# A change to a kernel

A Trainium2 kernel in Tile. Each change is traced through the code before it is run; then its result is given, and at the end why.

## The inputs

From the reference program:

~~~python
D_MODEL = 2048
BATCH = 1
SEQ = 256
DEPTH = 2
CHUNK = 64
Q_BLOCK = 128
HEAD_DIM = 128
EPS = 1e-6
A_HEADS = 6
A_DIM = A_HEADS * HEAD_DIM
B_HEADS = 6
B_Q_LORA = 512
B_KV_LORA = 256
B_NOPE = 128
B_ROPE = 64
B_V = 128
B_DIM = B_HEADS * B_V
ROPE_THETA = 10000.0
C_HEADS = 4
C_QK = 64
C_V = 2 * C_QK
C_DIM = C_HEADS * C_V
REL_BUCKETS = 32
REL_MAX_DIST = 128
D_MIX = A_DIM + B_DIM + C_DIM
IN_SIZES = (A_DIM, A_DIM, A_DIM, A_HEADS, A_DIM,
            B_Q_LORA, B_KV_LORA, B_ROPE, B_DIM,
            2 * C_HEADS * C_QK, 2 * C_HEADS * C_QK, C_DIM, C_DIM)
IN_OFFSETS = tuple(int(v) for v in np.cumsum(IN_SIZES)[:-1])
N_IN = int(sum(IN_SIZES))
kernel_name = "hybrid_fox_mla_diff_stream_encoder"
_drawn_inputs = setup_inputs
def setup_inputs(seed: int = 0) -> dict:
    key = jax.random.key(seed)
    ks = jax.random.split(key, 20)
    nrm = lambda k, shape, s: jax.random.normal(k, shape, jnp.float32) * s
    return {
        "x": nrm(ks[0], (BATCH, SEQ, D_MODEL), 1.0),
        "norm_g": 1.0 + nrm(ks[1], (DEPTH, D_MODEL), 0.02),
        "w_in": nrm(ks[2], (DEPTH, D_MODEL, N_IN), D_MODEL ** -0.5),
        "b_forget": jax.random.uniform(ks[3], (DEPTH, A_HEADS), jnp.float32, 1.0, 4.0),
        "mla_q_norm_g": 1.0 + nrm(ks[4], (DEPTH, B_Q_LORA), 0.02),
        "w_uq": nrm(ks[5], (DEPTH, B_Q_LORA, B_HEADS * (B_NOPE + B_ROPE)), B_Q_LORA ** -0.5),
        "mla_kv_norm_g": 1.0 + nrm(ks[6], (DEPTH, B_KV_LORA), 0.02),
        "w_ukv": nrm(ks[7], (DEPTH, B_KV_LORA, B_HEADS * (B_NOPE + B_V)), B_KV_LORA ** -0.5),
        "lambda_q1": nrm(ks[8], (DEPTH, C_QK), 0.1),
        "lambda_k1": nrm(ks[9], (DEPTH, C_QK), 0.1),
        "lambda_q2": nrm(ks[10], (DEPTH, C_QK), 0.1),
        "lambda_k2": nrm(ks[11], (DEPTH, C_QK), 0.1),
        "diff_subln_g": 1.0 + nrm(ks[12], (DEPTH, C_V), 0.02),
        "rel_bias": nrm(ks[13], (REL_BUCKETS, C_HEADS), 0.5),
        "w_out": nrm(ks[14], (DEPTH, D_MIX, D_MODEL), D_MIX ** -0.5),
        "final_norm_g": 1.0 + nrm(ks[15], (D_MODEL,), 0.02),
    }
def setup_inputs(seed=0):
    import zlib
    import numpy as np
    out = dict(_drawn_inputs(seed))
    spreads = {}
    factors = {'norm_g': 3.759,
     'mla_q_norm_g': 8.0,
     'mla_kv_norm_g': 8.0,
     'lambda_q1': 5.182,
     'lambda_k1': 2.682,
     'lambda_q2': 3.393,
     'lambda_k2': 4.754,
     'diff_subln_g': 8.0,
     'final_norm_g': 2.745}
    for name, (base, spread) in spreads.items():
        noise = np.random.default_rng([zlib.crc32(name.encode()), seed]).standard_normal(out[name].shape)
        drawn = base * np.exp(spread * noise) if base else spread * noise
        out[name] = __import__('jax').numpy.asarray(drawn.astype(out[name].dtype))
    for name, factor in factors.items():
        out[name] = (out[name] * factor).astype(out[name].dtype)
    return out
~~~

## The kernel

This version passes the check below.

~~~python
import math
from contextlib import ExitStack
import numpy as np
import concourse.bass as bass
import concourse.tile as tile
from concourse import mybir
from concourse._compat import with_exitstack
F32 = mybir.dt.float32
F32R = mybir.dt.float32r
I32 = mybir.dt.int32
AF = mybir.ActivationFunctionType
ALU = mybir.AluOpType
P = 128
D = 2048
S = 256
L = 2
KC = D // P
EPS = 1e-6
NA, NB, NC = 6, 6, 4
QL, KVL, ROPE = 512, 256, 64
SCALE_A = 1.0 / math.sqrt(128)
SCALE_B = 1.0 / math.sqrt(192)
SCALE_C = 1.0 / math.sqrt(64)
BIG = 1.0e30
FLT_BIG = 3.0e38
LAM_INIT = [0.8 - 0.6 * math.exp(-0.3 * l) for l in range(L)]
OFF = {}
_o = 0
for _n, _s in (("aq", 768), ("ak", 768), ("av", 768), ("af", 6), ("ag", 768), ("cq", QL), ("ckv", KVL),
               ("kr", ROPE), ("bg", 768), ("dq", 512), ("dk", 512), ("dv", 512), ("dg", 512)):
    OFF[_n] = _o
    _o += _s
NAT = {"n0": 384 + 6 + ROPE, "n1": 384, "n2": 512}
def layer_slots():
    t = ["n0"]
    t += [f"cq{i}" for i in range(4)] + [f"ckv{i}" for i in range(2)]
    for h in range(3):
        t += [f"aq{h}", f"ak{h}", f"ag{h}"]
    t += ["n1"]
    for h in range(3, 6):
        t += [f"aq{h}", f"ak{h}"] + ([f"ag{h}"] if h < 5 else ["n2", "ag5", "uqr"])
    for h in range(4):
        t += [f"dq{h}", f"dk{h}"] + ([f"dg{h}"] if h < 1 else [])
    for h in range(6):
        t += [f"uqk{h}"] + ([f"uv{h}"] if h % 2 == 0 else []) + [f"bg{h}"]
    t += ["dg1", "dg2", "dg3"]
    t += [f"wo{i}" for i in range(KC)]
    return t
def parts_of(name):
    if name in NAT:
        return [2 * NAT[name]] * 8
    if name == "uqr":
        return [2 * 384] * 2
    if name.startswith("uqk"):
        return [768]
    if name.startswith("uv"):
        return [512]
    return [1024] * 2
SLOTS = [(l, n) for l in range(L) for n in layer_slots()]
PARTS = []
_off = 0
for _l, _n in SLOTS:
    for _w in parts_of(_n):
        PARTS.append((_off, _w))
        _off += P * _w
WTOT = _off
MAXW = max(w for _, w in PARTS)
MIXED = [("a", h) for h in range(6)] + [("d", 0)] + [("b", h) for h in range(4)] + [
    ("d", 1), ("d", 2), ("b", 4), ("b", 5), ("d", 3)]
BLK = ((0, slice(0, 128)), (1, slice(128, 384)))
G0, GF, GQ, GKV, GS, NCOL = 0, 32, 48, 56, 60, 62
CMA, CMB, CID, CTR, CCO, CSI, NCST = 0, 128, 384, 512, 768, 896, 1024
@with_exitstack
def trunk(ctx: ExitStack, tc: tile.TileContext, xT, ws, cols, rows, relw, csts, oneh, out):
    nc = tc.nc
    PSUM = bass.MemoryType.PSUM
    const = ctx.enter_context(tc.tile_pool(name="const", bufs=1))
    wp = ctx.enter_context(tc.tile_pool(name="wp", bufs=1))
    ap_ = ctx.enter_context(tc.tile_pool(name="act", bufs=1))
    tp = ctx.enter_context(tc.tile_pool(name="tmp", bufs=2))
    dr = ctx.enter_context(tc.tile_pool(name="dr", bufs=1, space=bass.MemoryType.DRAM))
    pj = ctx.enter_context(tc.tile_pool(name="pj", bufs=3, space=PSUM))
    pss = ctx.enter_context(tc.tile_pool(name="pss", bufs=2, space=PSUM))
    pst = ctx.enter_context(tc.tile_pool(name="pst", bufs=1, space=PSUM))
    pso = ctx.enter_context(tc.tile_pool(name="pso", bufs=1, space=PSUM))
    psm = ctx.enter_context(tc.tile_pool(name="psm", bufs=1, space=PSUM))
    ctx.enter_context(tc.manual_schedule())
    V, A, G, T = nc.vector, nc.scalar, nc.gpsimd, nc.tensor
    RB, HB = 4, 5
    raw_t, half_t = {}, {}
    st = {"load": 0, "split": 0}
    def load_to(r):
        while st["load"] <= min(r, len(PARTS) - 1):
            i = st["load"]
            off, w = PARTS[i]
            t = wp.tile([P, MAXW], F32, tag="raw", name=f"raw{i}", bufs=RB)
            src = ws[off:off + P * w].rearrange("(p f) -> p f", p=P)
            n = 2 if i == 0 else 1
            for j in range(n):
                if i < 8:
                    load_start(i, j, n)
                c = slice(j * w // n, (j + 1) * w // n)
                nc.sync.dma_start(out=t[:, c], in_=src[:, c])
            raw_t[i] = t
            st["load"] += 1
    def split_to(j):
        while st["split"] <= min(j, len(PARTS) - 1):
            i = st["split"]
            w = PARTS[i][1]
            load_to(i)
            hi = wp.tile([P, MAXW], F32R, tag="whi", name=f"whi{i}", bufs=HB)
            lo = wp.tile([P, MAXW], F32R, tag="wlo", name=f"wlo{i}", bufs=HB)
            src = raw_t.pop(i)[:, :w]
            n = 2 if i == 0 else 1
            for j in range(n):
                if i < 8:
                    split_start(i, j, n)
                c = slice(j * w // n, (j + 1) * w // n)
                A.activation(hi[:, c], src[:, c], AF.Copy)
                V.tensor_tensor(out=lo[:, c], in0=src[:, c], in1=hi[:, c].bitcast(F32), op=ALU.subtract)
            half_t[i] = (hi, lo)
            load_to(i + RB)
            st["split"] += 1
    x0 = []
    def load_start(i, j, n):
        if i % 2 == 0 and j == 0:
            x0.append(ap_.tile([P, 4, S], F32, tag="v", name=f"x0_{i // 2}", bufs=3))
        c = slice(2 * (i % 2) + j, 2 * (i % 2) + j + 2 // n)
        nc.sync.dma_start(out=x0[-1][:, c, :], in_=xT[i // 2].rearrange("p (c t) -> p c t", c=4)[:, c, :])
    def split_start(i, j, n):
        for c in range(2 * i + j, 2 * i + j + 2 // n):
            xc = x0[i // 2][:, c % 4, :]
            X_now.chunk_hi(c, xc)
            X_now.chunk_lo(c, xc)
            X_now.square(c, xc, G, c % 2 == 1)
        if i == 3:
            G.dma_start(out=cst, in_=csts)
            G.dma_start(out=rowt, in_=rows[:, :2 * NA].to_broadcast([P, 2 * NA]))
        elif i == 7:
            G.dma_start(out=relt, in_=relw)
            G.dma_start(out=onet, in_=oneh)
    clock = [0]
    tasks = []
    def later(dt, fn):
        tasks.append((clock[0] + dt, fn))
    def tick(most=3):
        clock[0] += 1
        done = 0
        i = 0
        while i < len(tasks) and done < most:
            if tasks[i][0] <= clock[0]:
                fn = tasks.pop(i)[1]
                fn()
                done += 1
            else:
                i += 1
    nexth = [0]
    def take():
        j = nexth[0]
        nexth[0] += 1
        split_to(j)
        return half_t.pop(j)
    def after():
        split_to(nexth[0] - 1 + HB - 1)
        tick()
    colt = const.tile([P, NCOL], F32, name="colt")
    cst = const.tile([P, NCST], F32, name="cst")
    rowt = const.tile([P, 2 * NA], F32, name="rowt")
    relt = const.tile([32, NC], F32, name="relt")
    onet = ap_.tile([32, 512], F32, tag="rb", name="onet")
    lamc = const.tile([P, L], F32, name="lamc")
    A.dma_start(out=colt, in_=cols)
    epst = const.tile([P, 1], F32, name="epst")
    V.memset(epst, EPS)
    warm = tp.tile([P, 1], F32, tag="nm0", name="warm")
    V.memset(warm, 0.0)
    A.activation(warm, warm, AF.Exp)
    maskA, maskB = cst[:, CMA:CMA + 128], cst[:, CMB:CMB + 256]
    ident, tri = cst[:, CID:CID + P], cst[:, CTR:CTR + 256]
    ones = cst[:, CTR + 128:CTR + 256]
    one = cst[:, CTR + 128:CTR + 129]
    cosF = cst[:, CCO:CCO + 128].rearrange("p (q e) -> p q e", q=2)
    sinF = cst[:, CSI:CSI + 128].rearrange("p (q e) -> p q e", q=2)
    x1d = dr.tile([KC // 4, P, 1024], F32, name="x1d")
    cumd = dr.tile([NA, S], F32, name="cumd")
    reld = dr.tile([NC, P, 512], F32, name="reld")
    def load_x(l, g, eng):
        t = ap_.tile([P, 4, S], F32, tag="v", name=f"xg{l}_{g}", bufs=3)
        src = xT[g] if l == 0 else x1d[g]
        eng.dma_start(out=t, in_=src.rearrange("p (c t) -> p c t", c=4))
        return t
    def newton(y, u, v):
        V.scalar_tensor_tensor(out=u, in0=y, scalar=-0.5, in1=y, op0=ALU.mult, op1=ALU.mult)
        V.tensor_tensor(out=u, in0=u, in1=v, op=ALU.mult)
        V.scalar_tensor_tensor(out=y, in0=u, scalar=1.5, in1=y, op0=ALU.add, op1=ALU.mult)
    def rsqrt(v, n, name, eng=V):
        y = tp.tile([P, n], F32, tag="rsy", name=f"y_{name}")
        u = tp.tile([P, n], F32, tag="rsu", name=f"u_{name}")
        V.tensor_scalar(out=y.bitcast(I32), in0=v.bitcast(I32), scalar1=-0.5, scalar2=1597463007.0,
                        op0=ALU.mult, op1=ALU.add)
        for _ in range(3 if eng is V else 0):
            newton(y, u, v)
        for _ in range(0 if eng is V else 3):
            eng.tensor_tensor(out=u, in0=y, in1=y, op=ALU.mult)
            eng.tensor_tensor(out=u, in0=u, in1=v, op=ALU.mult)
            eng.tensor_scalar(out=u, in0=u, scalar1=-0.5, scalar2=1.5, op0=ALU.mult, op1=ALU.add)
            eng.tensor_tensor(out=y, in0=y, in1=u, op=ALU.mult)
        return y
    class X:
        def __init__(self, l):
            self.l = l
            self.h = ap_.tile([P, KC, 2, S], F32R, tag="h", name=f"h{l}")
            self.sq = ap_.tile([P, S], F32, tag="sqx", name=f"sqx{l}")
        def square(self, c, xc, eng, act=False):
            if c == 0:
                eng.tensor_tensor(out=self.sq, in0=xc, in1=xc, op=ALU.mult)
            else:
                t = tp.tile([P, S], F32, tag="sqt", name=f"sqt{self.l}_{c}")
                if act:
                    A.activation(t, xc, AF.Square)
                else:
                    eng.tensor_tensor(out=t, in0=xc, in1=xc, op=ALU.mult)
                eng.tensor_tensor(out=self.sq, in0=self.sq, in1=t, op=ALU.add)
        def chunk_hi(self, c, xc):
            A.activation(self.h[:, c, 0, :], xc, AF.Copy, scale=self.g(c))
        def chunk_lo(self, c, xc):
            V.scalar_tensor_tensor(out=self.h[:, c, 1, :], in0=xc, scalar=self.g(c),
                                   in1=self.h[:, c, 0, :].bitcast(F32), op0=ALU.mult, op1=ALU.subtract)
        def g(self, c):
            return colt[:, G0 + 16 * self.l + c:G0 + 16 * self.l + c + 1]
    def sums(dst, sq):
        for q in range(2):
            T.matmul(dst[:, q:q + 1], lhsT=sq[:, q * P:(q + 1) * P], rhs=one, start=True, stop=True)
    def spread(dst, col):
        n = col.shape[1]
        for q in range(n):
            T.matmul(dst[:, q * P:(q + 1) * P], lhsT=col[:, q:q + 1].to_broadcast([P, P]), rhs=ident,
                     start=True, stop=True)
    X_now = X(0)
    load_to(RB - 1)
    def rel_task():
        p = psm.tile([P, 512], F32, tag="psm", name="ps_rel")
        T.matmul(p[:NC, :], lhsT=relt, rhs=onet, start=True, stop=True)
        t = ap_.tile([NC, 512], F32, tag="v", name="relrow", bufs=3)
        A.activation(t, p[:NC, :], AF.Copy, scale=-1.0)
        G.dma_start(out=reld, in_=t.unsqueeze(1).to_broadcast([NC, P, 512]))
    def lam_task():
        lamt = ap_.tile([P, 2 * 4 * 64], F32, tag="v", name="lamt", bufs=3)
        G.dma_start(out=lamt, in_=rows[:, 2 * NA:].to_broadcast([P, 2 * 4 * 64]))
        later(4, lambda: lam_go(lamt))
    def lam_go(lamt):
        lv = lamt.rearrange("p (l k e) -> p l k e", l=L, k=4)
        for l in range(L):
            pr = tp.tile([P, 2, 64], F32, tag="junk", name=f"lampr{l}", bufs=1)
            V.tensor_tensor(out=pr[:, 0, :], in0=lv[:, l, 0, :], in1=lv[:, l, 1, :], op=ALU.mult)
            V.tensor_tensor(out=pr[:, 1, :], in0=lv[:, l, 2, :], in1=lv[:, l, 3, :], op=ALU.mult)
            sm = tp.tile([P, 2], F32, tag="lamsm", name=f"lamsm{l}", bufs=1)
            V.reduce_sum(out=sm, in_=pr, axis=mybir.AxisListType.X)
            A.activation(sm, sm, AF.Exp)
            V.tensor_tensor(out=lamc[:, l:l + 1], in0=sm[:, 0:1], in1=sm[:, 1:2], op=ALU.subtract)
            V.tensor_scalar(out=lamc[:, l:l + 1], in0=lamc[:, l:l + 1], scalar1=LAM_INIT[l], scalar2=None,
                            op0=ALU.add)
    class Layer:
        def __init__(self, l, x):
            self.l, self.x = l, x
            self.n = f"L{l}"
            self.m = ap_.tile([P, KC, 2, S], F32R, tag="m2", name=f"m{l}")
            self.mixed = set()
            self.v, self.qk, self.bias, self.sg, self.ct = {}, {}, {}, {}, {}
        def stat(self):
            p = psm.tile([P, 512], F32, tag="psm", name=f"ps_st{self.n}")
            sums(p, self.x.sq)
            v = tp.tile([P, 2], F32, tag="rsv", name=f"v_x{self.n}")
            V.tensor_scalar(out=v, in0=p[:, 0:2], scalar1=1.0 / D, scalar2=EPS, op0=ALU.mult, op1=ALU.add)
            y = rsqrt(v, 2, f"x{self.n}")
            self.rs = ap_.tile([P, 2], F32, tag="rs", name=f"rs{self.n}")
            V.tensor_copy(out=self.rs, in_=y)
            self.rsb = ap_.tile([P, S], F32, tag="rsb", name=f"rsb{self.n}")
            def go():
                p2 = psm.tile([P, 512], F32, tag="psm", name=f"ps_sp{self.n}")
                spread(p2, self.rs)
                V.tensor_copy(out=self.rsb, in_=p2[:, :S])
            return go
        def feat(self, ps, k0, n, hi, lo, wcol, src, wide=True):
            act, kc = src
            for i in range(n):
                k = k0 + i
                w = slice(wcol + i * P, wcol + (i + 1) * P)
                first, last = k == 0, k == kc - 1
                if wide:
                    T.matmul(ps, lhsT=hi[:, w], rhs=act[:, k, :, :].rearrange("p s t -> p (s t)"), start=first,
                             stop=False)
                    T.matmul(ps[:, S:], lhsT=lo[:, w], rhs=act[:, k, 0, :], start=False, stop=last)
                else:
                    T.matmul(ps, lhsT=hi[:, w], rhs=act[:, k, 0, :], start=first, stop=False)
                    T.matmul(ps, lhsT=hi[:, w], rhs=act[:, k, 1, :], start=False, stop=False)
                    T.matmul(ps, lhsT=lo[:, w], rhs=act[:, k, 0, :], start=False, stop=last)
        def natural(self, pq, k0, n, hi, lo, width, src):
            act, kc = src
            for i in range(n):
                k = k0 + i
                w = slice(i * width, (i + 1) * width)
                for q in pq:
                    t = slice(q * P, (q + 1) * P)
                    T.matmul(pq[q][:, :width], lhsT=act[:, k, 0, t], rhs=hi[:, w], start=(k == 0), stop=False)
                    T.matmul(pq[q][:, :width], lhsT=act[:, k, 0, t], rhs=lo[:, w], start=False, stop=False)
                    T.matmul(pq[q][:, :width], lhsT=act[:, k, 1, t], rhs=hi[:, w], start=False, stop=(k == kc - 1))
        def run(self, name):
            src = (self.x.h, KC)
            if name in NAT:
                w = NAT[name]
                pool, tag = (pss, "pss") if name == "n0" else (pj, "pj")
                pq = {q: pool.tile([P, 512], F32, tag=tag, name=f"pj{self.n}{name}_{q}") for q in range(2)}
                for j in range(8):
                    hi, lo = take()
                    self.natural(pq, 2 * j, 2, hi, lo, w, src)
                    after()
                if name == "n0":
                    later(4, lambda: self.post_n0(pq))
                else:
                    getattr(self, "post_" + name)(pq)
            elif name == "uqr":
                pq = {q: pj.tile([P, 512], F32, tag="pj", name=f"pj{self.n}{name}_{q}") for q in range(2)}
                for j in range(2):
                    hi, lo = take()
                    self.natural(pq, 2 * j, 2, hi, lo, 384, self.cqs)
                    after()
                self.post_uqr(pq)
            elif name.startswith("uqk"):
                h = int(name[3:])
                hi, lo = take()
                ps = pj.tile([P, 512], F32, tag="pj", name=f"pj{self.n}uq{h}")
                self.feat(ps[:, :S], 0, 4, hi, lo, 0, self.cqs, False)
                self.feat(ps[:, S:], 0, 2, hi, lo, 512, self.ckvs, False)
                after()
                self.qk["b", h] = qk = ap_.tile([P, 2 * S], F32, tag="qk", name=f"qk{self.n}b{h}", bufs=2)
                V.tensor_tensor(out=qk, in0=ps, in1=self.rb, op=ALU.mult)
                later(1, lambda: self.split("b", h, 2))
            elif name.startswith("uv"):
                h = int(name[2:])
                hi, lo = take()
                ps = pj.tile([P, 512], F32, tag="pj", name=f"pj{self.n}uv{h}")
                for q in range(2):
                    self.natural({q: ps[:, q * S:(q + 1) * S]}, 0, 2, hi, lo, 2 * P, self.ckvs)
                after()
                t = ap_.tile([P, 2, 2 * P], F32, tag="v", name=f"v{self.n}b{h}", bufs=3)
                for q in range(2):
                    A.activation(t[:, q, :], ps[:, q * S:(q + 1) * S], AF.Copy, scale=self.rkv[:, q:q + 1])
                self.v["b", h], self.v["b", h + 1] = (t, 0), (t, 1)
            else:
                ps = pj.tile([P, 512], F32, tag="pj", name=f"pj{self.n}{name}")
                wo = name.startswith("wo")
                if wo:
                    src = (self.m, KC)
                wide = (self.l, name) != (L - 1, f"wo{KC - 1}")
                for j in range(2):
                    while wo and not self.mixed.issuperset(range(8 * j + 8)):
                        tick(4)
                    hi, lo = take()
                    self.feat(ps if wide else ps[:, :S], 8 * j, 8, hi, lo, 0, src, wide)
                    after()
                kind = name.rstrip("0123456789")
                getattr(self, "post_" + kind)(int(name[len(kind):]), ps)
        def whole(self, ps):
            t = tp.tile([P, S], F32, tag="half", name=f"t{self.n}{ps.name}")
            A.activation(t, ps[:, S:], AF.Copy)
            V.tensor_tensor(out=t, in0=ps[:, :S], in1=t, op=ALU.add)
            return t
        def post_v(self, pq, grp, h0, n, rs):
            t = ap_.tile([P, 2, n * P], F32, tag="v", name=f"v{self.n}{grp}{h0}", bufs=3)
            for q in range(2):
                A.activation(t[:, q, :], pq[q][:, :n * P], AF.Copy, scale=rs[:, q:q + 1])
            for i in range(n):
                self.v[grp, h0 + i] = (t, i)
        def post_n0(self, pq):
            n, l = self.n, self.l
            z = tp.tile([P, 2, NA], F32, tag="fz", name=f"fz{n}", bufs=1)
            for q in range(2):
                V.scalar_tensor_tensor(out=z[:, q, :], in0=pq[q][:, 384:390], scalar=self.rs[:, q:q + 1],
                                       in1=rowt[:, NA * l:NA * (l + 1)], op0=ALU.mult, op1=ALU.add)
            kx = tp.tile([P, 2, ROPE], F32, tag="gt", name=f"kx{n}", bufs=1)
            self.post_v(pq, "a", 0, 3, self.rs)
            for q in range(2):
                A.activation(kx[:, q, :], pq[q][:, 390:454], AF.Copy, scale=self.rs[:, q:q + 1])
            e = tp.tile([P, 2, NA], F32, tag="fe", name=f"fe{n}", bufs=1)
            lf = tp.tile([P, 2, NA], F32, tag="lf", name=f"lf{n}", bufs=1)
            V.scalar_tensor_tensor(out=e, in0=z, scalar=-1.0, in1=z, op0=ALU.mult, op1=ALU.max)
            def logs():
                A.activation(e, e, AF.Exp, scale=-1.0)
                A.activation(e, e, AF.Ln, bias=1.0)
                later(1, lambda: V.scalar_tensor_tensor(out=lf, in0=z, scalar=0.0, in1=e, op0=ALU.min,
                                                        op1=ALU.subtract))
                later(3, cums)
            kp = tp.tile([P, 2, 192], F32, tag="qb", name=f"kp{n}", bufs=1)
            G.memset(kp, 0.0)
            b = tp.tile([P, 2, ROPE], F32, tag="junk", name=f"kb{n}", bufs=1)
            G.tensor_tensor(out=b[:, :, 0:32], in0=kx[:, :, 32:64], in1=sinF[:, :, 0:32], op=ALU.mult)
            G.tensor_tensor(out=b[:, :, 32:64], in0=kx[:, :, 0:32], in1=sinF[:, :, 32:64], op=ALU.mult)
            G.tensor_tensor(out=kx, in0=kx, in1=cosF, op=ALU.mult)
            G.tensor_tensor(out=kp[:, :, 64:128], in0=kx, in1=b, op=ALU.add)
            def cums():
                p = psm.tile([P, 512], F32, tag="psm", name=f"ps_cum{n}")
                T.matmul(p[:NA, 0:S], lhsT=lf[:, 0, :], rhs=tri, start=True, stop=False)
                T.matmul(p[:NA, P:S], lhsT=lf[:, 1, :], rhs=tri[:, 0:P], start=False, stop=True)
                c = tp.tile([NA, S], F32, tag="m", name=f"cumr{n}")
                V.tensor_copy(out=c, in_=p[:NA, 0:S])
                G.dma_start(out=cumd, in_=c)
                self.cum_rows(0)
                later(2, cumq)
            def cumq():
                p = psm.tile([P, 512], F32, tag="psm", name=f"ps_cuq{n}")
                T.matmul(p[:, 0:NA], lhsT=tri[:, 0:P], rhs=lf[:, 0, :], start=True, stop=True)
                T.matmul(p[:, NA:2 * NA], lhsT=ones, rhs=lf[:, 0, :], start=True, stop=False)
                T.matmul(p[:, NA:2 * NA], lhsT=tri[:, 0:P], rhs=lf[:, 1, :], start=False, stop=True)
                self.cumq = ap_.tile([P, 2, NA], F32, tag="cumq", name=f"cumq{n}")
                V.tensor_copy(out=self.cumq.rearrange("p q h -> p (q h)"), in_=p[:, 0:2 * NA])
            def keyT():
                p = psm.tile([P, 512], F32, tag="psm", name=f"ps_krT{n}")
                for q in range(2):
                    T.transpose(p[:, q * P:(q + 1) * P], kp[:, q, 64:192], ident)
                    T.transpose(p[:, S + q * P:S + (q + 1) * P], kp[:, q, 0:128], ident)
                p = p.rearrange("p (a t) -> p a t", a=2)
                self.krT = ap_.tile([P, 2, P], F32, tag="krT", name=f"krT{n}")
                self.krh = ap_.tile([P, 2, S], F32R, tag="krh", name=f"krh{n}")
                self.krl = ap_.tile([P, 2, S], F32R, tag="krl", name=f"krl{n}")
                A.activation(self.krT, p[:, :, 0:P], AF.Copy)
                A.activation(self.krh, p, AF.Copy)
                V.tensor_tensor(out=self.krl, in0=p, in1=self.krh.bitcast(F32), op=ALU.subtract)
            later(2, logs)
            later(6, keyT)
        def cum_rows(self, h):
            self.cumb = ap_.tile([P, 3, S], F32, tag="big", name=f"cumb{self.n}{h}")
            G.dma_start(out=self.cumb, in_=cumd[h:h + 3].unsqueeze(0).to_broadcast([P, 3, S]))
        def post_n1(self, pq):
            self.post_v(pq, "a", 3, 3, self.rs)
        def post_n2(self, pq):
            self.post_v(pq, "d", 0, 4, self.rs)
        def post_q(self, grp, h, ps, scale):
            self.qk[grp, h] = qk = ap_.tile([P, 2 * S], F32, tag="qk", name=f"qk{self.n}{grp}{h}", bufs=2)
            V.scalar_tensor_tensor(out=qk[:, :S], in0=self.whole(ps), scalar=-scale, in1=self.rsb,
                                   op0=ALU.mult, op1=ALU.mult)
        def post_k(self, grp, h, ps):
            V.tensor_tensor(out=self.qk[grp, h][:, S:], in0=self.whole(ps), in1=self.rsb, op=ALU.mult)
            later(1, lambda: self.split(grp, h, 1))
        def split(self, grp, h, dt):
            qk = self.qk.pop((grp, h))
            hi = ap_.tile([P, 384], F32R, tag="qkhi", name=f"qkhi{self.n}{grp}{h}", bufs=2)
            lo = ap_.tile([P, 384], F32R, tag="qklo", name=f"qklo{self.n}{grp}{h}", bufs=2)
            A.activation(hi, qk[:, P:], AF.Copy)
            V.tensor_tensor(out=lo, in0=qk[:, P:], in1=hi.bitcast(F32), op=ALU.subtract)
            later(dt, lambda: self.scores(grp, h, qk, hi, lo))
        def post_aq(self, h, ps):
            later(1, lambda: self.decay(h))
            self.post_q("a", h, ps, SCALE_A)
        def post_ak(self, h, ps):
            self.post_k("a", h, ps)
        def relative(self, h):
            self.bias["d", h] = b = tp.tile([P, 384], F32, tag="dec", name=f"rel{self.n}{h}")
            base = reld[:]
            for c0, n, first in ((0, 128, 255), (128, 256, 127)):
                G.dma_start(out=b[:, c0:c0 + n],
                            in_=bass.AP(base.tensor, base.offset + h * P * 512 + first, [[511, P], [1, n]]))
            G.memset(b[0:64, 64:128], BIG)
            G.memset(b[0:64, 320:384], BIG)
        def post_dq(self, h, ps):
            self.relative(h)
            self.post_q("d", h, ps, SCALE_C)
        def post_dk(self, h, ps):
            self.post_k("d", h, ps)
        def gate(self, grp, h, ps):
            g = tp.tile([P, S], F32, tag="g", name=f"g{self.n}{grp}{h}")
            V.tensor_tensor(out=g, in0=self.whole(ps), in1=self.rsb, op=ALU.mult)
            def curve():
                t = tp.tile([P, S], F32, tag="gt", name=f"gt{self.n}{grp}{h}", bufs=1)
                A.activation(t, g, AF.Tanh, scale=0.5)
                later(1, lambda: go(t))
            def go(t):
                s = ap_.tile([P, S], F32, tag="sg", name=f"sg{self.n}{grp}{h}", bufs=3)
                V.scalar_tensor_tensor(out=s, in0=t, scalar=1.0, in1=g, op0=ALU.add, op1=ALU.mult)
                self.sg[grp, h] = s
                if grp == "d":
                    self.join(h)
            later(1, curve)
        def post_ag(self, h, ps):
            self.gate("a", h, ps)
        def post_bg(self, h, ps):
            self.gate("b", h, ps)
        def post_dg(self, h, ps):
            self.gate("d", h, ps)
        def join(self, h):
            if h in self.ct and ("d", h) in self.sg:
                self.mix(MIXED.index(("d", h)), self.ct.pop(h), 0.5 * (1.0 - LAM_INIT[self.l]), self.sg.pop(("d", h)))
        def mix(self, c, o, scale, s):
            m = tp.tile([P, S], F32, tag="m", name=f"m{self.n}{c}")
            V.scalar_tensor_tensor(out=m, in0=o, scalar=scale, in1=s, op0=ALU.mult, op1=ALU.mult)
            def split():
                A.activation(self.m[:, c, 0, :], m, AF.Copy)
                G.tensor_tensor(out=self.m[:, c, 1, :], in0=m, in1=self.m[:, c, 0, :].bitcast(F32),
                                op=ALU.subtract)
                self.mixed.add(c)
            later(1, split)
        def latent(self, i, ps, first, last, name, gcol):
            if i == 0:
                h = ap_.tile([P, 4 if name == "cq" else 2, 2, S], F32R, tag=name, name=f"{name}{self.n}")
                sq = ap_.tile([P, S], F32, tag="sqx" if name == "cq" else "ckvsq", name=f"{name}sq{self.n}")
                self.lat = getattr(self, "lat", {})
                self.lat[name] = (h, sq)
            h, sq = self.lat[name]
            t = tp.tile([P, S], F32, tag="g", name=f"lt{self.n}{name}{i}")
            V.tensor_tensor(out=t, in0=self.whole(ps), in1=self.rsb, op=ALU.mult)
            g = colt[:, gcol + i:gcol + i + 1]
            later(1, lambda: A.activation(h[:, i, 0, :], t, AF.Copy, scale=g))
            later(2, lambda: V.scalar_tensor_tensor(out=h[:, i, 1, :], in0=t, scalar=g,
                                                    in1=h[:, i, 0, :].bitcast(F32), op0=ALU.mult, op1=ALU.subtract))
            if i == 0:
                G.tensor_tensor(out=sq, in0=t, in1=t, op=ALU.mult)
            else:
                u = tp.tile([P, S], F32, tag="sqt", name=f"ls{self.n}{name}{i}")
                G.tensor_tensor(out=u, in0=t, in1=t, op=ALU.mult)
                G.tensor_tensor(out=sq, in0=sq, in1=u, op=ALU.add)
        def post_cq(self, i, ps):
            self.latent(i, ps, i == 0, i == 3, "cq", GQ + 4 * self.l)
        def post_ckv(self, i, ps):
            self.latent(i, ps, i == 0, i == 1, "ckv", GKV + 2 * self.l)
            if i == 1:
                self.cqs, self.ckvs = (self.lat["cq"][0], 4), (self.lat["ckv"][0], 2)
                later(6, self.latstat)
        def latstat(self):
            n = self.n
            p = psm.tile([P, 512], F32, tag="psm", name=f"ps_ls{n}")
            sums(p[:, 0:2], self.lat["cq"][1])
            sums(p[:, 2:4], self.lat["ckv"][1])
            v = tp.tile([P, 4], F32, tag="rsv4", name=f"v_l{n}", bufs=1)
            V.tensor_scalar(out=v[:, 0:2], in0=p[:, 0:2], scalar1=1.0 / QL, scalar2=EPS, op0=ALU.mult, op1=ALU.add)
            V.tensor_scalar(out=v[:, 2:4], in0=p[:, 2:4], scalar1=1.0 / KVL, scalar2=EPS, op0=ALU.mult, op1=ALU.add)
            y = rsqrt(v, 4, f"l{n}")
            self.rl = ap_.tile([P, 4], F32, tag="rl", name=f"rl{n}")
            V.tensor_scalar(out=self.rl[:, 0:2], in0=y[:, 0:2], scalar1=-SCALE_B, scalar2=None, op0=ALU.mult)
            V.tensor_copy(out=self.rl[:, 2:4], in_=y[:, 2:4])
            self.rqs, self.rkv = self.rl[:, 0:2], self.rl[:, 2:4]
            def go():
                p2 = psm.tile([P, 512], F32, tag="psm", name=f"ps_lb{n}")
                spread(p2, self.rl)
                self.rb = ap_.tile([P, 2 * S], F32, tag="rb", name=f"rb{n}")
                A.activation(self.rb, p2, AF.Copy)
            later(2, go)
        def post_uqr(self, pq):
            n = self.n
            self.qrT = ap_.tile([P, 3, P], F32, tag="big", name=f"qrT{n}")
            self.qrh = ap_.tile([P, 3, P], F32R, tag="qrh", name=f"qrh{n}")
            self.qrl = ap_.tile([P, 3, P], F32R, tag="qrl", name=f"qrl{n}")
            for q in range(2):
                qx = tp.tile([P, NB, ROPE], F32, tag="s1", name=f"qx{n}{q}")
                A.activation(qx.rearrange("p h e -> p (h e)"), pq[q][:, :384], AF.Copy, scale=self.rqs[:, q:q + 1])
                b = tp.tile([P, NB, ROPE], F32, tag="qb", name=f"qb{n}{q}", bufs=1)
                G.tensor_tensor(out=b[:, :, 0:32], in0=qx[:, :, 32:64],
                                in1=sinF[:, q, 0:32].unsqueeze(1).to_broadcast([P, NB, 32]), op=ALU.mult)
                G.tensor_tensor(out=b[:, :, 32:64], in0=qx[:, :, 0:32],
                                in1=sinF[:, q, 32:64].unsqueeze(1).to_broadcast([P, NB, 32]), op=ALU.mult)
                G.tensor_tensor(out=qx, in0=qx, in1=cosF[:, q, :].unsqueeze(1).to_broadcast([P, NB, ROPE]),
                                op=ALU.mult)
                G.tensor_tensor(out=qx, in0=qx, in1=b, op=ALU.add)
                def go(q=q, qx=qx):
                    p = psm.tile([P, 512], F32, tag="psm", name=f"ps_qr{n}{q}")
                    for i in range(3):
                        T.transpose(p[:, i * P:(i + 1) * P], qx[:, 2 * i:2 * i + 2, :].rearrange("p h e -> p (h e)"),
                                    ident)
                    p = p[:, :384].rearrange("p (i t) -> p i t", i=3)
                    A.activation(self.qrh if q else self.qrT, p, AF.Copy)
                    if q:
                        V.tensor_tensor(out=self.qrl, in0=p, in1=self.qrh.bitcast(F32), op=ALU.subtract)
                later(4 + q, go)
        def decay(self, h):
            self.bias["a", h] = b = tp.tile([P, 384], F32, tag="dec", name=f"dec{self.n}{h}")
            cq = [self.cumq[:, t, h:h + 1] for t in range(2)]
            rows = self.cumb[:, h % 3, :]
            for o, t, k in ((0, 0, 0), (256, 1, 128)):
                V.scalar_tensor_tensor(out=b[:, o:o + P], in0=rows[:, k:k + P], scalar=cq[t], in1=maskA,
                                       op0=ALU.subtract, op1=ALU.add)
            V.tensor_scalar(out=b[:, P:2 * P], in0=rows[:, 0:P], scalar1=cq[1], scalar2=None, op0=ALU.subtract)
            if h == 2:
                self.cum_rows(3)
        def scores(self, grp, h, qk, hi, lo):
            n = f"{self.n}{grp}{h}"
            rows = [slice(0, 64), slice(64, 128)] if grp == "d" else [slice(0, P)]
            if grp == "b":
                bias = (maskB[:, P:], maskB)
            else:
                b = self.bias.pop((grp, h))
                bias = [b[:, c] for _, c in BLK]
            ss, ms = [], []
            for i, r in enumerate(rows):
                ps = pss.tile([P, 512], F32, tag="pss", name=f"pss{n}_{i}")
                prods = [(0, qk[r, 0:P], qk[r, S:S + P])]
                for a, b in ((hi, hi), (hi, lo), (lo, hi)):
                    prods.append((1, a[r, 0:P], b[r, P:384]))
                if grp == "b":
                    prods.insert(1, (0, self.qrT[:, h // 2, :], self.krT[:, h % 2, :]))
                    for a, b in ((self.qrh, self.krh), (self.qrh, self.krl), (self.qrl, self.krh)):
                        prods.append((1, a[:, h // 2, :], b[:, h % 2, :]))
                for j, (t, a, b) in enumerate(prods):
                    T.matmul(ps[:, BLK[t][1]], lhsT=a, rhs=b, start=(j == 0 or prods[j - 1][0] != t),
                             stop=(j + 1 == len(prods) or prods[j + 1][0] != t))
                s = tp.tile([P, 384], F32, tag=f"s{i}", name=f"s{n}_{i}")
                m = tp.tile([P, 2], F32, tag=f"nm{i}", name=f"nm{n}_{i}")
                for t, c in BLK:
                    V.tensor_tensor_reduce(out=s[:, c], in0=ps[:, c], in1=bias[t], scale=1.0, scalar=FLT_BIG,
                                           op0=ALU.add, op1=ALU.min, accum_out=m[:, t:t + 1])
                ss.append(s)
                ms.append(m)
            later(1, lambda: self.exps(grp, h, ss, ms))
        def exps(self, grp, h, ss, ms):
            e = tp.tile([P, 4], F32, tag="es", name=f"es{self.n}{grp}{h}")
            for i, (s, m) in enumerate(zip(ss, ms)):
                for t, c in BLK:
                    A.activation(s[:, c], s[:, c], AF.Exp, bias=m[:, t:t + 1], scale=-1.0,
                                 accum_out=e[:, 2 * i + t:2 * i + t + 1])
            later(1, lambda: self.norms(grp, h, ss, e))
        def norms(self, grp, h, ss, e):
            n = 2 * len(ss)
            r = tp.tile([P, 4], F32, tag="r", name=f"r{self.n}{grp}{h}")
            V.reciprocal(out=r[:, :n], in_=e[:, :n])
            s = ss[0]
            if grp == "d":
                s2 = ss[1]
                V.tensor_scalar(out=r[:, 2:4], in0=r[:, 2:4], scalar1=lamc[:, self.l:self.l + 1], scalar2=None,
                                op0=ALU.mult)
                for t, c in BLK:
                    V.tensor_scalar(out=s2[:, c], in0=s2[:, c], scalar1=r[:, 2 + t:3 + t], scalar2=None, op0=ALU.mult)
            for t, c in BLK:
                if grp == "d":
                    V.scalar_tensor_tensor(out=s[:, c], in0=s[:, c], scalar=r[:, t:t + 1], in1=s2[:, c],
                                           op0=ALU.mult, op1=ALU.subtract)
                else:
                    V.tensor_scalar(out=s[:, c], in0=s[:, c], scalar1=r[:, t:t + 1], scalar2=None, op0=ALU.mult)
            later(2, lambda: self.turn(grp, h, s))
        def turn(self, grp, h, s):
            n = f"{self.n}{grp}{h}"
            p = pst.tile([P, 512], F32, tag="pst", name=f"pst{n}")
            for i in range(3):
                T.transpose(p[:, i * P:(i + 1) * P], s[:, i * P:(i + 1) * P], ident)
            w = tp.tile([P, 384], F32, tag="w", name=f"w{n}")
            A.activation(w, p[:, :384], AF.Copy)
            later(2, lambda: self.values(grp, h, w))
        def values(self, grp, h, w):
            n = f"{self.n}{grp}{h}"
            if grp != "d" and (grp, h) not in self.sg:
                return later(1, lambda: self.values(grp, h, w))
            vt, i = self.v.pop((grp, h))
            v0, v1 = vt[:, 0, i * P:(i + 1) * P], vt[:, 1, i * P:(i + 1) * P]
            o = pso.tile([P, 512], F32, tag="pso", name=f"pso{n}")
            if grp != "d":
                T.matmul(o[:, 0:S], lhsT=v0, rhs=w[:, 0:S], start=True, stop=False)
                T.matmul(o[:, P:S], lhsT=v1, rhs=w[:, S:384], start=False, stop=True)
                self.mix(MIXED.index((grp, h)), o[:, 0:S], 0.5, self.sg.pop((grp, h)))
                return
            T.matmul(o[:, 0:P], lhsT=w[:, 0:P], rhs=v0, start=True, stop=True)
            T.matmul(o[:, P:S], lhsT=w[:, P:S], rhs=v0, start=True, stop=False)
            T.matmul(o[:, P:S], lhsT=w[:, S:384], rhs=v1, start=False, stop=True)
            if h == 0:
                self.ssd = ap_.tile([P, NC, 2], F32, tag="ssd", name=f"ssd{self.n}")
            c = ap_.tile([P, S], F32, tag="cn", name=f"cn{n}", bufs=2)
            A.activation(c, o[:, 0:S], AF.Copy)
            for t in range(2):
                j = tp.tile([P, P], F32, tag="junk", name=f"junk{n}{t}", bufs=1)
                A.activation(j, o[:, t * P:(t + 1) * P], AF.Square, accum_out=self.ssd[:, h, t:t + 1])
            def inverse():
                v = tp.tile([P, 2], F32, tag="rsv", name=f"v_d{n}")
                V.tensor_scalar(out=v, in0=self.ssd[:, h, :], scalar1=1.0 / 128, scalar2=EPS,
                                op0=ALU.mult, op1=ALU.add)
                y = rsqrt(v, 2, f"d{n}", G)
                later(2, lambda: scale(y))
            def scale(y):
                for t in range(2):
                    V.tensor_scalar(out=c[:, t * P:(t + 1) * P], in0=c[:, t * P:(t + 1) * P], scalar1=y[:, t:t + 1],
                                    scalar2=None, op0=ALU.mult)
                later(1, go)
            def go():
                p = psm.tile([P, 512], F32, tag="psm", name=f"psc{n}")
                for t in range(2):
                    T.transpose(p[:, t * P:(t + 1) * P], c[:, t * P:(t + 1) * P], ident)
                ct = ap_.tile([P, S], F32, tag="ct", name=f"ct{n}", bufs=4)
                A.activation(ct, p[:, 0:S], AF.Copy, scale=colt[:, GS + self.l:GS + self.l + 1])
                self.ct[h] = ct
                self.join(h)
            later(1, inverse)
        def begin_out(self):
            self.xg = {}
            if self.l + 1 < L:
                self.xn = X(self.l + 1)
            else:
                self.fin = ap_.tile([P, KC, S], F32, tag="h", name="fin")
                self.xn = None
                self.fsq = ap_.tile([P, S], F32, tag="sqx", name="fsq")
            for g in range(2):
                self.xg[g] = load_x(self.l, g, G)
        def post_wo(self, c, ps):
            g, i = divmod(c, 4)
            if i == 0 and g + 2 < 4:
                self.xg[g + 2] = load_x(self.l, g + 2, G)
            xc = self.xg[g][:, i, :]
            if self.xn is not None or c < KC - 1:
                V.tensor_tensor(out=xc, in0=self.whole(ps), in1=xc, op=ALU.add)
            else:
                V.tensor_tensor(out=xc, in0=ps[:, :S], in1=xc, op=ALU.add)
            if self.xn is not None:
                self.xn.square(c, xc, G)
                later(1, lambda: self.xn.chunk_hi(c, xc))
                later(2, lambda: self.xn.chunk_lo(c, xc))
                if i == 3:
                    G.dma_start(out=x1d[g].rearrange("p (c t) -> p c t", c=4), in_=self.xg[g])
            else:
                if c == 1:
                    t = tp.tile([P, 1], F32, tag="nm0", name="early")
                    A.activation(t, epst, AF.Sqrt)
                A.activation(self.fin[:, c, :], xc, AF.Copy, scale=colt[:, GF + c:GF + c + 1])
                if c == 0:
                    G.tensor_tensor(out=self.fsq, in0=xc, in1=xc, op=ALU.mult)
                    return
                t = tp.tile([P, S], F32, tag="sqt", name=f"fsq{c}")
                if c < KC - 1:
                    G.tensor_tensor(out=t, in0=xc, in1=xc, op=ALU.mult)
                    G.tensor_tensor(out=self.fsq, in0=self.fsq, in1=t, op=ALU.add)
                else:
                    V.tensor_tensor(out=t, in0=xc, in1=xc, op=ALU.mult)
                    self.fsq = (self.fsq, t)
        def finish(self):
            ps = [psm.tile([P, 512], F32, tag="psm", name="ps_fin0"), pso.tile([P, 512], F32, tag="pso", name="ps_fin1")]
            a, b = self.fsq
            for last, sq in ((False, a), (True, b)):
                for q in range(2):
                    T.matmul(ps[q][:, 0:1], lhsT=sq[:, q * P:(q + 1) * P], rhs=one, start=not last, stop=last)
            v = tp.tile([P, 2], F32, tag="rsv", name="v_fin")
            y = tp.tile([P, 2], F32, tag="rsy", name="y_fin")
            u = tp.tile([P, 2], F32, tag="rsu", name="u_fin")
            for q in range(2):
                A.activation(y[:, q:q + 1], ps[q][:, 0:1], AF.Sqrt, scale=1.0 / D, bias=epst)
                V.tensor_scalar(out=v[:, q:q + 1], in0=ps[q][:, 0:1], scalar1=1.0 / D, scalar2=EPS,
                                op0=ALU.mult, op1=ALU.add)
            V.reciprocal(out=y, in_=y)
            newton(y, u, v)
            rb = psm.tile([P, 512], F32, tag="psm", name="ps_finb")
            spread(rb, y)
            c = 0
            for g, n in enumerate((1, 2, 2, 2, 2, 2, 2, 3)):
                f = self.fin[:, c:c + n, :]
                V.tensor_tensor(out=f, in0=f, in1=rb[:, :S].unsqueeze(1).to_broadcast([P, n, S]), op=ALU.mult)
                (A if g % 2 else nc.sync).dma_start(out=out[c:c + n].rearrange("c p t -> p c t"), in_=f)
                c += n
    for l in range(L):
        lay = Layer(l, X_now)
        go = []
        later(9, lambda: go.append(lay.stat()))
        later(10, lambda: go.pop()())
        if l == 0:
            later(15, lam_task)
            later(21, rel_task)
        for name in layer_slots():
            if name == "wo0":
                lay.begin_out()
            lay.run(name)
        X_now = lay.xn
    lay.finish()
def _t5_buckets(rel):
    starts = np.array([8, 12, 16, 23, 32, 46, 64, 91])
    n = np.abs(rel)
    large = 7 + np.searchsorted(starts, n, side="right")
    return (rel > 0) * 16 + np.where(n < 8, n, large)
def _constants():
    f = np.float32
    c = np.zeros((P, NCST), f)
    p = np.arange(P)
    k1 = np.arange(128)
    k2 = np.arange(256)
    c[:, CMA:CMA + 128] = np.where(k1[None] > p[:, None], f(BIG), f(0))
    c[:, CMB + 128:CMB + 256] = np.where(k1[None] // 64 > p[:, None] // 64, f(BIG), f(0))
    c[:, CID:CID + 128] = np.eye(P, dtype=f)
    c[:, CTR:CTR + 256] = (k2[None] >= p[:, None])
    inv = (f(10000.0) ** (-np.arange(32, dtype=f) / f(32))).astype(f)
    for q in range(2):
        ang = (p + 128 * q).astype(f)[:, None] * inv[None]
        co, si = np.cos(ang).astype(f), np.sin(ang).astype(f)
        c[:, CCO + 64 * q:CCO + 64 * (q + 1)] = np.concatenate([co, co], 1)
        c[:, CSI + 64 * q:CSI + 64 * (q + 1)] = np.concatenate([-si, si], 1)
    one = np.zeros((32, 512), f)
    b = _t5_buckets(np.arange(511) - 255)
    one[b, np.arange(511)] = 1
    return c, one
def _pack(w_in, w_uq, w_ukv, w_out):
    def blocks(w, c0, n):
        return w[:, c0:c0 + n].reshape(-1, P, n).transpose(1, 0, 2)
    parts = []
    for l, name in SLOTS:
        wi, uq, ukv = w_in[l], w_uq[l], w_ukv[l]
        wo = w_out[l].reshape(KC, P, D)[[{"a": 0, "b": 6, "d": 12}[g] + h for g, h in MIXED]].reshape(D, D)
        if name == "n0":
            w = np.concatenate([blocks(wi, OFF["av"], 384), blocks(wi, OFF["af"], 6), blocks(wi, OFF["kr"], 64)], 2)
        elif name == "n1":
            w = blocks(wi, OFF["av"] + 384, 384)
        elif name == "n2":
            w = blocks(wi, OFF["dv"], 512)
        elif name == "uqr":
            w = uq.reshape(QL, NB, 192)[:, :, 128:].reshape(4, P, 384).transpose(1, 0, 2)
        elif name.startswith("uqk"):
            h = int(name[3:])
            w = np.concatenate([blocks(uq, 192 * h, 128).reshape(P, 512), blocks(ukv, 256 * h, 128).reshape(P, 256)], 1)
        elif name.startswith("uv"):
            h = int(name[2:])
            w = np.concatenate([blocks(ukv, 256 * i + 128, 128) for i in (h, h + 1)], 2)
        else:
            kind = name.rstrip("0123456789")
            i = int(name[len(kind):])
            w = blocks(wo, P * i, P) if kind == "wo" else blocks(wi, OFF[kind] + P * i, P)
        w = w.reshape(P, -1)
        at = 0
        for tot in parts_of(name):
            parts.append(w[:, at:at + tot].reshape(-1))
            at += tot
    return np.concatenate(parts)
def kernel(**inputs):
    import concourse.bacc as _bacc
    from concourse.bass_utils import run_bass_kernel_spmd as _run
    i = {k: np.asarray(v) for k, v in inputs.items()}
    def col(a, n):
        return a.reshape(-1, n, P).transpose(2, 0, 1).reshape(P, -1)
    cst, one = _constants()
    arrays = {
        "xT": np.ascontiguousarray(i["x"][0].T.reshape(4, 4, P, S).transpose(0, 2, 1, 3).reshape(4, P, 4 * S)),
        "ws": _pack(i["w_in"], i["w_uq"], i["w_ukv"], i["w_out"]),
        "cols": np.ascontiguousarray(np.concatenate([
            col(i["norm_g"], 16), col(i["final_norm_g"], 16), col(i["mla_q_norm_g"], 4), col(i["mla_kv_norm_g"], 2),
            col(i["diff_subln_g"], 1)], 1)),
        "rows": np.ascontiguousarray(np.concatenate([
            i["b_forget"].reshape(-1),
            np.stack([i["lambda_q1"], i["lambda_k1"], i["lambda_q2"], i["lambda_k2"]], 1).reshape(-1)])[None]),
        "relw": np.ascontiguousarray(i["rel_bias"]),
        "csts": cst,
        "oneh": one,
    }
    nc = _bacc.Bacc("TRN2", target_bir_lowering=False, num_devices=1)
    args = {n: nc.dram_tensor(f"in_{n}", a.shape, mybir.dt.from_np(a.dtype), kind="ExternalInput").ap()
            for n, a in arrays.items()}
    out = nc.dram_tensor("out_x", (KC, P, S), F32, kind="ExternalOutput").ap()
    with tile.TileContext(nc) as tc:
        trunk(tc, out=out, **args)
    r = _run(nc, [{f"in_{n}": a for n, a in arrays.items()}], core_ids=[0])
    y = r.results[0]["out_x"]
    return np.ascontiguousarray(y.reshape(D, S).T)[None]
~~~

## The check

Each version is built for the chip and then run in the instruction-level simulator with its race detector on. The run must end, and the outputs must be finite and agree with the reference within bounds. A version can fail by a data race, a semaphore race, a deadlock, NaN or inf, wrong values, a read of memory that it has not written, or a refusal by the build. The simulator fills memory that was never written with NaN and refuses most reads of bytes that still belong to an earlier tile. Tile gives a tile its slot at its first write; tiles of one tag take their slots in the order in which the code first writes them, while other ready work may be reordered; a deadlock over slots is found when the kernel is built.

## Change 1, to the kernel above

~~~diff
--- before.py
+++ after.py
@@ -118,21 +118,31 @@
                 c = slice(j * w // n, (j + 1) * w // n)
                 A.activation(hi[:, c], src[:, c], AF.Copy)
                 V.tensor_tensor(out=lo[:, c], in0=src[:, c], in1=hi[:, c].bitcast(F32), op=ALU.subtract)
+            if 8 <= i < 13:
+                square_start(i - 8)
             half_t[i] = (hi, lo)
             load_to(i + RB)
             st["split"] += 1
-    x0 = []
+    x0 = ap_.tile([P, KC, S], F32, tag="m2", name="x0")
     def load_start(i, j, n):
-        if i % 2 == 0 and j == 0:
-            x0.append(ap_.tile([P, 4, S], F32, tag="v", name=f"x0_{i // 2}", bufs=3))
         c = slice(2 * (i % 2) + j, 2 * (i % 2) + j + 2 // n)
-        nc.sync.dma_start(out=x0[-1][:, c, :], in_=xT[i // 2].rearrange("p (c t) -> p c t", c=4)[:, c, :])
+        nc.sync.dma_start(out=x0[:, 4 * (i // 2):4 * (i // 2) + 4, :][:, c, :],
+                          in_=xT[i // 2].rearrange("p (c t) -> p c t", c=4)[:, c, :])
+    def square_start(i):
+        q = [x0[:, 4 * j:4 * j + 4, :] for j in range(4)]
+        if i < 4:
+            A.activation(q[i], q[i], AF.Square)
+            if i % 2:
+                V.tensor_tensor(out=q[i - 1], in0=q[i - 1], in1=q[i], op=ALU.add)
+        else:
+            V.tensor_tensor(out=q[0], in0=q[0], in1=q[2], op=ALU.add)
+            V.tensor_tensor(out=x0[:, 0:2, :], in0=x0[:, 0:2, :], in1=x0[:, 2:4, :], op=ALU.add)
+            V.tensor_tensor(out=X_now.sq, in0=x0[:, 0, :], in1=x0[:, 1, :], op=ALU.add)
     def split_start(i, j, n):
         for c in range(2 * i + j, 2 * i + j + 2 // n):
-            xc = x0[i // 2][:, c % 4, :]
+            xc = x0[:, c, :]
             X_now.chunk_hi(c, xc)
             X_now.chunk_lo(c, xc)
-            X_now.square(c, xc, G, c % 2 == 1)
         if i == 3:
             G.dma_start(out=cst, in_=csts)
             G.dma_start(out=rowt, in_=rows[:, :2 * NA].to_broadcast([P, 2 * NA]))
@@ -170,6 +180,11 @@
     onet = ap_.tile([32, 512], F32, tag="rb", name="onet")
     lamc = const.tile([P, L], F32, name="lamc")
     A.dma_start(out=colt, in_=cols)
+    idle = tp.tile([P, 384], F32R, tag="qb", name="idle", bufs=1)
+    V.memset(idle.bitcast(F32), 0.0)
+    ps_idle = psm.tile([P, 512], F32, tag="psm", name="ps_idle")
+    for i in range(9):
+        T.matmul(ps_idle[:, :384], lhsT=idle[:, :P], rhs=idle, start=True, stop=True)
     epst = const.tile([P, 1], F32, name="epst")
     V.memset(epst, EPS)
     warm = tp.tile([P, 1], F32, tag="nm0", name="warm")
@@ -211,15 +226,12 @@
             self.l = l
             self.h = ap_.tile([P, KC, 2, S], F32R, tag="h", name=f"h{l}")
             self.sq = ap_.tile([P, S], F32, tag="sqx", name=f"sqx{l}")
-        def square(self, c, xc, eng, act=False):
+        def square(self, c, xc, eng):
             if c == 0:
                 eng.tensor_tensor(out=self.sq, in0=xc, in1=xc, op=ALU.mult)
             else:
                 t = tp.tile([P, S], F32, tag="sqt", name=f"sqt{self.l}_{c}")
-                if act:
-                    A.activation(t, xc, AF.Square)
-                else:
-                    eng.tensor_tensor(out=t, in0=xc, in1=xc, op=ALU.mult)
+                eng.tensor_tensor(out=t, in0=xc, in1=xc, op=ALU.mult)
                 eng.tensor_tensor(out=self.sq, in0=self.sq, in1=t, op=ALU.add)
         def chunk_hi(self, c, xc):
             A.activation(self.h[:, c, 0, :], xc, AF.Copy, scale=self.g(c))
@@ -264,7 +276,7 @@
         def __init__(self, l, x):
             self.l, self.x = l, x
             self.n = f"L{l}"
-            self.m = ap_.tile([P, KC, 2, S], F32R, tag="m2", name=f"m{l}")
+            self.m = None
             self.mixed = set()
             self.v, self.qk, self.bias, self.sg, self.ct = {}, {}, {}, {}, {}
         def stat(self):
@@ -491,6 +503,8 @@
             if h in self.ct and ("d", h) in self.sg:
                 self.mix(MIXED.index(("d", h)), self.ct.pop(h), 0.5 * (1.0 - LAM_INIT[self.l]), self.sg.pop(("d", h)))
         def mix(self, c, o, scale, s):
+            if self.m is None:
+                self.m = ap_.tile([P, KC, 2, S], F32R, tag="m2", name=f"m{self.l}")
             m = tp.tile([P, S], F32, tag="m", name=f"m{self.n}{c}")
             V.scalar_tensor_tensor(out=m, in0=o, scalar=scale, in1=s, op0=ALU.mult, op1=ALU.mult)
             def split():
~~~

### Trace

1. Diff in order.
- `split_to`: parts 8 to 12 also call `square_start(i - 8)`, before `half_t[i]` is set.
- `x0`: from four `[P,4,S]` tiles in tag `v` (bufs=3) to one `[P,16,256]` F32 tile in tag `m2` (bufs=1).
- `load_start`: sync-queue DMAs into slices of that tile.
- `square_start`: in-place squares and a tree of adds, ending in `X_now.sq` (tag `sqx`).
- `split_start`: reads `x0[:, c, :]`; its `square` call is gone.
- New `idle` (tp, tag `qb`, F32R, 384 wide), `ps_idle` (psm, one bank), 9 matmuls.
- `X.square` loses `act`.
- `Layer.m` starts as None and is made in `mix` (tag `m2`).

2. Loads. For i=0, n=2: c is 0:1 and then 1:2 inside chunks 0:4. For i=1: c = 2:4, chunks 2 and 3. For i=4: base 8, c = 0:2, chunks 8 and 9. For i=7: base 12, c = 2:4, chunks 14 and 15. All 16 chunks are written once. The source `xT[i // 2]` viewed as 4 chunks takes the same `c`, so the shapes agree. `x0` is bound before the first call, `load_to(RB - 1)`, which stands after `X_now = X(0)`.

3. Readers in `split_start`. Part 0 covers c=0 then c=1; part 1 covers 2 and 3; part 7 covers 14 and 15. Is every chunk loaded before the split? `split_to` calls `load_to(i)` first, and the DMA traces in that call. Each `xc` is `[P,256]`, as before, so hi and lo of `h` get the same data.

4. The squares. Trip i=8: A squares q[0], chunks 0..3, in place. Their last readers are `chunk_hi` on A and `chunk_lo` on V, traced at parts 0 and 1. The V read against the A write is a WAR hazard on a pool tile, and Tile tracks it. Trip 9: q[1] squared, q[0] += q[1]. Trip 10: q[2] squared. Trip 11: q[3] squared; chunks 12..15 were read at parts 6 and 7, which precede part 11; q[2] += q[3]. Trip 12: q[0] += q[2]; chunks 0:2 += chunks 2:4; `sq` = chunk 0 + chunk 1. This counts chunks 0..15 exactly once. Each add inside `x0` has output equal to in0 with the same pattern, and the last writes another tile, `sq`, so no shifted overlap arises. Output and both inputs are SBUF F32 starting at partition 0, legal for VectorE.

5. Is `X_now.sq` written before `stat` reads it? `take` for part j sets `nexth` = j+1; `after` calls `split_to(j + 4)` and then `tick`, making the clock j+1. `stat` is queued with due time 9, so it runs in the tick after part 8. In that same `after`, `split_to(12)` runs first, and part 12 performs `square_start(4)`. So the write of `sq` is traced just before the `sums` matmuls. The margin is zero parts, but the order holds: `split_to(nexth[0] - 1 + HB - 1)` stands above `tick()`. Before the due time nothing else reads `sq`.

6. Rebinding: does `X_now` still mean layer 0 at part 12? It changes only after the loop over `layer_slots()` of layer 0, so yes. The next `sqx` tile, `cqsq`, is first written in `post_cq` after part 9, at clock 10, after `stat`. Its slot wait is on PE reads already traced.

7. Tag `m2`. The slot is max-sized: `m` takes 16*2*256*4 = 32768 B, `x0` takes 16384 B, so there is no growth. `x0` ends with the last add of part 12. The first `mix` of layer 0 needs a head's `sg` and `values`; `ag0` comes after both `cq` and `ckv`, far later. `m0` gets its first write in A's `split` inside `mix`, after `x0`'s last access. `m1` is first written in layer 1, after `wo15` has traced all its reads of `m0`. No cycle: the accesses a later tile waits for are all earlier in code order.

8. Can `src = (self.m, KC)` capture None? It is evaluated on entry to `wo0`, before the `mixed` loop. Heads of group a and several of group b have mixed by then; `self.m` has been set by the first of them, and `self.m is None` prevents a second allocation. The delayed `split` reads `self.m` on the same object. The loop still requires 0..7 to be mixed before the first half is used, and all of 0..15 before the second.

9. Tag `v` loses four early tiles. The remaining order is `vL0a0` (clock 12), `lamt`, `relrow`, then `vL0a3`; fewer claimants on three slots makes no new wait. The slot size stays 4 KiB through `xg` tiles.

10. `idle`: 384*4 = 1536 B, the same as `kp` (2*192) and `b` (6*64). The V memset covers all 384 columns, so the matmuls read only written bytes. `kp`'s G memset comes later and waits for PE's reads, a tracked release. `lhsT` is `[128,128]`, `rhs` `[128,384]`, output 384 fp32 = 1536 B in one bank. Each has `start=True`, so overwriting is sound. `ps_idle` is never read; its release depends on its matmuls only, and `ps_stL0` takes the bank afterwards with `start=True`, writing its own columns before V reads 0:2.

11. Dtype: memset goes through `idle.bitcast(F32)`, while the operand is F32R. Does a builder check demand an F32R producer? Every other F32R tile here is written with an F32R output, so this form is new. The Trainium skill does not say. Zero is exact in either format, so values are safe; a refusal remains the residual risk.

12. Remaining calls: `self.xn.square(c, xc, G)` matches the new signature, and the `act=True` caller is removed. The removed G accumulation carried no wait that another line needs. The summation order changes only rounding.

13. Weighing: no failure follows from the printed lines. The riskiest new access is `stat`'s read of `sq`, closed by `split_to` preceding `tick` in `after`. The unproved point is the bitcast memset feeding an F32R matmul. The forecast is a pass.

Verdict before the run: it passes the check (chance of passing: 84 in 100).

### Result

The version deadlocked.

~~~text
DeadlockException: Deadlock detected!
Tile raw17_460 (needed by I-461, InstDMACopy from kernel.py::103) is waiting for a slot of tag 'raw' of pool 'wp' (bufs=4); all of that tag's slots are held by raw13_331, raw14_355, raw15_399, raw16_437.
Tile sqx0_115 (needed by I-436, InstTensorTensor from kernel.py::140) is waiting for a slot of tag 'sqx' of pool 'act' (bufs=1); all of that tag's slots are held by cqsqL0_406.
If the tiles on a line above must be live at the same time, raise bufs= for their tag or give some of them another tag.
  line 858, in kernel: with tile.TileContext(nc) as tc:
~~~

## Trying a fix

The first message line only follows: `raw17` waits in program order behind `sqx0`, whose write I-436 waits for the one `sqx` slot, held by `cqsqL0`. In `split_to`, `for j in range(n)` overwrites the bound `j`, so a call stops after one part (the first splits parts 0 and 1). Hence `after` of part k splits part k+2, not k+4. `square_start(4)`, tied to part 12, is traced after weight part 10, but `stat` reads `sq` at clock 9 (part 8) and `post_cq` writes `cqsqL0` after part 9. The change's condition `8 <= i < 13` sets this off. The sum must be complete by split 10. Moving the five trips to parts 6 to 10 does that without altering the kernel-wide lookahead, as renaming `j` would.

~~~diff
--- before.py
+++ after.py
@@ -119,6 +119,6 @@
                 A.activation(hi[:, c], src[:, c], AF.Copy)
                 V.tensor_tensor(out=lo[:, c], in0=src[:, c], in1=hi[:, c].bitcast(F32), op=ALU.subtract)
-            if 8 <= i < 13:
-                square_start(i - 8)
+            if 6 <= i < 11:
+                square_start(i - 6)
             half_t[i] = (hi, lo)
             load_to(i + RB)
~~~

Split 10 now writes `sqx0` inside `after` of part 8, just before `tick` reaches clock 9 and runs `stat`; `cqsqL0` follows after part 9. The quarters are squared at splits 6, 7, 8 and 9, each after its last `chunk_hi` and `chunk_lo`; the last quarter's readers are traced at splits 6 and 7. No space is added. The margin is zero parts but fixed by code order. The bitcast memset feeding the F32R `idle` matmuls remains the unproved risk. Chance of passing: 88 in 100.

The patched version passed the check.

The pass confirms that completing the sum at split 10 removes the deadlock, and that the bitcast memset is accepted. It settles nothing about the chip. The patch cures the fault and keeps the change's tree of adds. In the cause, "`raw17` waits in program order behind `sqx0`" is loose: the message prints two separate waits, and the code links them through the V queue. "a call stops after one part" means at most one, since later `take` calls split none.

## Why change 1 failed

A bufs=1 tag passes from tile to tile in the code order of first writes, and the next tile waits for the last use of the one before. `cqsqL0` is free only after `latstat`, which is coded later than I-436. Before the change, `X_now.square` ran inside `split_start` for parts 0 to 7, so `sqx0` was written and complete before both `stat` and `post_cq(0)`.

On a chip. The build stops while the instructions are being ordered, so no program exists and nothing reaches a chip.

The trace in hindsight. Step 5 went wrong: "In that same `after`, `split_to(12)` runs first, and part 12 performs `square_start(4)`." It took the argument for the part reached. Running the calls by hand gives part 10 there, two short. Step 6 named the collision, `cqsq` "first written in `post_cq` after part 9", but rested on that count. Step 13 then offered `split_to` preceding `tick` as the closing line. Step 3 also misplaced the loads, without harm: when `split_to` calls `load_to(i)`, part i has already been loaded, by `load_to(RB - 1)` or by `load_to(i + RB)` of an earlier split.

The same miscount hid a second fault. `stat` reads `self.x.sq` in the `after` of part 8, when `square_start(2)` is the latest trip traced, so nothing had written `sqx0`. The message does not report that read, and no run shows how it would be reported. The patched version lacks the fault, since its tree ends at part 10, which is split in that `after` before `tick`.

To carry over. When a tile's first write moves to a later trip of a prefetch helper, run the helper's loop by hand, including any reuse of its bound as an inner loop variable. Then compare that write with the tile's first reader and with the next first write of the same bufs=1 tag.
